# A change to a kernel

A Trainium2 kernel in raw Bass. Each change is traced through the code before it is run; then its result is given, and at the end why.

## The inputs

From the reference program:

~~~python
D_MODEL = 1024
BATCH = 1
SEQ = 256
DEPTH = 2
SGU_CHUNK = 128
SGU_GROUPS = 4
SGU_WIDTH = 512
SGU_GROUP_W = SGU_WIDTH // SGU_GROUPS
SSM_WIDTH = 512
SSM_GROUP = 16
SSM_GROUPS = SSM_WIDTH // SSM_GROUP
SSM_STATE = 64
DT_MIN = 0.001
DT_MAX = 0.1
ATT_HEADS = 8
HEAD_DIM = 64
ATT_WIDTH = ATT_HEADS * HEAD_DIM
MOBA_BLOCK = 256
MOBA_TOPK = 3
Q_CHUNK = 128
N_BRANCH = 3
IN_COLS = 2 * SGU_WIDTH + SSM_WIDTH + 3 * ATT_WIDTH + N_BRANCH * D_MODEL
D_FF = -(-8 * D_MODEL // (3 * 256)) * 256
DN_ALPHA = (2 * DEPTH) ** 0.25
DN_BETA = (8 * DEPTH) ** -0.25
LN_EPS = 1e-5
NEG_INF = -1e30
DEPTH_2 = 1
CTX_LEN = 256
GRID_W = 64
H_M = 8
D_HM = 64
W_M = H_M * D_HM
H_R = 8
D_HR = 64
W_R = H_R * D_HR
MIX_W = W_M + W_R
W_LORA = 64
A_LORA = 64
G_LORA = 128
CONV_K = 3
CONV_CH = 2 * W_M + 3 * W_R
SECTION_WIDTHS = (W_M, W_M, W_R, W_R, W_R, W_M, W_M, 4 * H_M, W_LORA, W_LORA, A_LORA, G_LORA)
IN_COLS_2 = sum(SECTION_WIDTHS)
CHUNK = 64
N_GROUPS = 4
E_PER_GROUP = 8
def setup_inputs(seed=0):
    out = dict(first_inputs(seed))
    for name, value in second_inputs(seed + 1).items():
        if name != "x":
            out[name + "_2"] = value
    return out
def setup_inputs(seed=0):
    import zlib
    import numpy as np
    out = dict(_drawn_inputs(seed))
    spreads = {}
    factors = {'sgu_ln_g': 5.478,
     'sgu_ln_b': 7.02,
     'sgu_b': 4.491,
     'ssm_lambda_re': 64.0,
     'ssm_lambda_im': 28.896,
     'ssm_log_dt': 27.24,
     'ssm_b_re': 37.44,
     'ssm_b_im': 35.856,
     'ssm_c_re': 23.56,
     'ssm_c_im': 30.296,
     'glu_b': 25.149,
     'm_bias_i_2': 3.523,
     'm_norm_w_2': 3.095,
     'r_kk_2': 35.754,
     'r_ka_2': 3.331,
     'r_norm_w_2': 3.056,
     'r_norm_b_2': 14.485,
     'ln2_b_2': 2.823,
     'rt_g_b_2': 4.578,
     'rt_e_b_2': 12.711}
    for name, (base, spread) in spreads.items():
        noise = np.random.default_rng([zlib.crc32(name.encode()), seed]).standard_normal(out[name].shape)
        drawn = base * np.exp(spread * noise) if base else spread * noise
        out[name] = jnp.asarray(drawn.astype(out[name].dtype))
    for name, factor in factors.items():
        out[name] = (out[name] * factor).astype(out[name].dtype)
    return out
~~~

## The kernel

This version passes the check below. Parts that the changes do not touch are left out, as marked.

~~~python
import math
from contextlib import ExitStack
import numpy as np
import concourse.bass as bass
from concourse import mybir
ALU = mybir.AluOpType
ACT = mybir.ActivationFunctionType
AX_X = mybir.AxisListType.X
F32 = mybir.dt.float32
P = 128
D = 1024
DC = D // P
T = 256
TT = T // P
DEPTH = 2
BANK = 512
BANKS = 8
# ... lines 18 to 20 left out
HEADS = 8
HD = 64
# ... lines 23 to 27 left out
TWO_PI = 6.283185
MAGIC = 1.5 * 2.0 ** 23
# ... lines 30 to 44 left out
    return units + [None] * (-len(units) % SLOTS)
def layer_groups():
# ... lines 47 to 67 stand in the diff
        keys += [("br", x, i) for i in range(4)]
    keys += [("mo", tt, hf) for tt in range(TT) for hf in range(2)]
# ... lines 70 to 74 left out
def layer_closes():
    closes = {("ssm", 1): ("w_in", 2), ("v", 1): ("w_in", 1), ("u", 1): ("w_in", 0), ("q", 1): ("w_in", 3),
              ("k", 1): ("w_in", 4), ("av", 1): ("w_in", 5), ("glu", 1): ("glu_w", 0), ("br", 0, 3): ("w_a", 0),
              ("br", 1, 3): ("w_b", 0), ("br", 2, 3): ("w_c", 0)}
    closes |= {("gate", 2 * c + 1): ("w_in", 6 + c) for c in range(6)}
# ... lines 80 to 85 stand in the diff
        self.name, self.times, self.groups, self.units, self.closes = name, times, groups, units, closes
class Tickets:
    def __init__(self, phases, pick, n, counted=lambda ph, key: 1):
        self.at, base = {}, [0] * n
        for ph in phases:
            per = [0] * n
            keys = pick(ph)
            assert n == BANKS or ph.times == 1 or len(keys) % n == 0
            here = {}
            for i, key in enumerate(keys):
# ... lines 96 to 102 left out
    def value(self, key, it, ago=0):
# ... lines 104 to 106 left out
class Chain:
    def __init__(self, sem, base=0, it=0, per=0):
        self.sem, self.base, self.it, self.per, self.n = sem, base, it, per, 0
    def count(self):
        self.n += 1
        return self.it * self.per + (self.base + self.n)
    def end(self, times=1):
        assert times == 1 or self.per == self.n, f"a run of the body has {self.n} steps"
        return self.base + times * self.n
class Kit:
    def __init__(self, nc, ctx, phases, events):
# ... lines 118 to 128 left out
        sem = lambda name: ctx.enter_context(nc.semaphore(name))
        self.bank_filled = [sem(f"bank{b}_filled") for b in range(BANKS)]
        self.bank_drained = [sem(f"bank{b}_drained") for b in range(BANKS)]
# ... lines 132 to 135 left out
        self.sem = {name: sem(name) for name in events}
        self.psum = ctx.enter_context(nc.psum_tensor("psum", [P, BANKS, BANK], F32))
        self.slot = ctx.enter_context(nc.sbuf_tensor("ring", [P, SLOTS, SLOT], F32))
    def bank(self, key):
        return self.psum[:, self.banks.at[key][0], :]
    def full(self, key):
        return self.used_up(self.closes[key]) if key in self.closes else self.bank_filled[self.banks.at[key][0]]
    def full_count(self, key, it=0, ago=0):
        if key in self.closes:
            return self.ring.value(self.closes[key], it, ago)[1] + 1
        return self.fills.value(key, it, ago)[1]
    def empty(self, key):
        return self.bank_drained[self.banks.at[key][0]]
    def empty_count(self, key, it=0):
        return self.banks.value(key, it)[1]
    def drained_count(self, key, it=0, ago=0):
        return self.banks.value(key, it, ago)[1] + 1
    def used_up(self, key):
        return self.slot_used[self.ring.at[key][0]]
    def free_count(self, key, it=0):
# ... lines 156 to 158 left out
    def landed_count(self, key, it=0):
        _, first, per = self.landings.at[key]
# ... lines 161 to 165 left out
    def count(self, name, it=0, n=None):
        unit = 16 if name.startswith("dma_") else 1
        n = self.per[name] if n is None else n
        return it * (self.per[name] * unit) + n * unit
LAYER_EVENTS = dict(
    params_free=1, dma_params=29, dma_ln=4, x_in=4, dt_row=1, ssm_dt=1, ssm_angle=1, ssm_trig=1, ssm_bbar=1,
    angle=8, cos_sin=8, scanned=8, h_ready=8, y_gelu=4, glu_out=1,
# ... lines 173 to 175 left out
def layer_sync(sp, K, A):
    with sp.Fori(0, DEPTH) as l:
# ... lines 178 to 182 left out
        def load_in(c):
            sp.wait_ge(K.used_up(("w_in", c)), K.free_count(("w_in", c), l))
            sp.sem_inc(K.sync_steps, 1)
# ... lines 186 to 190 left out
        sp.sem_inc(K.sync_steps, 1)
# ... lines 192 to 210 left out
        for kind, c in list(filter(None, layer_units()))[2:]:
            if kind == "w_in":
                load_in(c)
            elif kind in src:
                sp.wait_ge(K.used_up((kind, c)), K.free_count((kind, c), l))
                sp.sem_inc(K.sync_steps, 1)
                weights = rows(src[kind])
                sp.dma_start(K.slot_like((kind, c), weights), weights).then_inc(K.landed((kind, c)), 16)
            elif kind == "w_out":
                if c == 0:
                    sp.wait_ge(K.empty(("y", 3)), K.drained_count(("y", 3), l))
                    sp.sem_inc(K.sync_steps, 1)
# ... lines 223 to 225 left out
                sp.sem_inc(K.sync_steps, 1)
                weights = rows(A["w_out"])[:, :, c * BANK:(c + 1) * BANK]
                sp.dma_start(K.slot_like((kind, c), weights), weights).then_inc(K.landed((kind, c)), 16)
            elif kind == "w13":
                sp.wait_ge(K.used_up((kind, c)), K.free_count((kind, c), l))
                sp.sem_inc(K.sync_steps, 1)
# ... lines 232 to 234 left out
            else:
                sp.wait_ge(K.used_up((kind, c)), K.free_count((kind, c), l))
                sp.sem_inc(K.sync_steps, 1)
                weights = rows(A["ffn_w2"])[:, c * W2_ROWS:min((c + 1) * W2_ROWS, FC), :]
                sp.dma_start(K.slot_like((kind, c), weights), weights).then_inc(K.landed((kind, c)), 16)
def layer_tensor(pe, K):
# ... lines 241 to 244 left out
    with pe.Fori(0, DEPTH) as l:
# ... lines 246 to 266 left out
        def tokens(name, unit, tiles=range(TT)):
            pe.wait_ge(K.landed(("w_in", unit)), K.landed_count(("w_in", unit), l))
            w = K.weights(("w_in", unit), DC, BANK)
            for tt in tiles:
                pe.wait_ge(K.empty((name, tt)), K.empty_count((name, tt), l))
                bank = K.bank((name, tt))
# ... lines 273 to 282 stand in the diff
            turned("xT", tt)
            tokens("v", 1, [tt])
        project("ssm", 2)
        pe.wait_ge(K.sem["dma_params"], K.count("dma_params", l))
        pe.wait_ge(K.empty(("vec", 0)), K.empty_count(("vec", 0), l))
        bank = K.bank(("vec", 0))
# ... lines 289 to 292 left out
        bank = K.bank(("wT", 0))
# ... lines 294 to 296 left out
        for i, nat in enumerate((K.c_nat_re, K.c_nat_im)):
# ... lines 298 to 302 left out
        project("u", 0)
        pe.wait_ge(K.sem["ssm_bbar"], K.count("ssm_bbar", l))
        for i, nat in enumerate((K.bbar_re, K.bbar_im)):
            pe.wait_ge(K.empty(("BT", i)), K.empty_count(("BT", i), l))
            bank = K.bank(("BT", i))
# ... lines 308 to 314 stand in the diff
                for i in range(2):
                    pe.wait_ge(K.empty(("BT", i)), K.drained_count(("BT", i), l))
                    pe.wait_ge(K.empty(("ssm", i)), K.drained_count(("ssm", i), l))
            for j in range(2):
                pe.wait_ge(K.empty(("bu", n, j)), K.empty_count(("bu", n, j), l))
            for i, w in enumerate((K.bT_re, K.bT_im)):
                for j in range(2):
                    rows = slice(32 * (j0 + j), 32 * (j0 + j) + 32)
                    ins = pe.matmul(pairs(K.bank(("bu", n, j)))[:, i, :], w[rows, b * P:(b + 1) * P], K.zssm[rows, b, :],
                                    start=True, stop=True)
                    if i == 1:
                        ins.then_inc(K.full(("bu", n, j)), 1)
        def state_outputs(b):
# ... lines 328 to 332 left out
            for half in range(2):
                pe.wait_ge(K.sem["h_ready"], K.count("h_ready", l, 2 * b + half + 1))
                for j in range(2):
# ... lines 336 to 345 stand in the diff
        for i in range(2):
            pe.wait_ge(K.empty(("mix", i)), K.empty_count(("mix", i), l))
            bank = pairs(K.bank(("mix", i)))
            bias = K.sgu_bias[0:1, 2 * i * P:(2 * i + 2) * P].rearrange("o (j t) -> o j t", j=2)
            pe.matmul(bank.rearrange("p j (a t) -> p j a t", a=TT), K.ones[0:1, 0:P],
                      bias.unsqueeze(2).broadcast_to([1, 2, TT, P]), start=True, stop=False)
# ... lines 352 to 357 left out
        def attend_scores(h):
# ... lines 359 to 362 left out
            pe.sem_inc(K.tensor_steps, 1)
# ... lines 364 to 369 left out
            for i, (bank, rows) in enumerate(two):
# ... lines 371 to 379 left out
        def attend_out(hp):
            pe.wait_ge(K.empty(("o", hp)), K.empty_count(("o", hp), l))
            bank = K.bank(("o", hp))
            for h in (2 * hp, 2 * hp + 1):
                pe.wait_ge(K.empty(("pT", h)), K.drained_count(("pT", h), l))
                if h == 0:
                    for i in range(TT):
                        pe.wait_ge(K.empty(("av", i)), K.drained_count(("av", i), l))
                    pe.sem_inc(K.tensor_steps, 1)
                out = bank[(h % 2) * HD:(h % 2) * HD + HD, 0:T]
                pe.matmul(out, K.av[:, 0, h * HD:(h + 1) * HD], K.probT[:, h % 2, 0:T], start=True, stop=False)
                ins = pe.matmul(out[:, P:T], K.av[:, 1, h * HD:(h + 1) * HD], K.probT[:, h % 2, T:T + P], start=False, stop=True)
            ins.then_inc(K.full(("o", hp)), 1)
# ... lines 393 to 395 left out
            channels(("gate",), n, w, K.xT, j0=2 * (n % 2))
# ... lines 397 to 412 stand in the diff
            for i in range(4):
# ... lines 414 to 417 left out
        attend_values(HEADS - 1)
# ... lines 419 to 423 left out
        attend_out(HEADS // 2 - 1)
        pe.wait_ge(K.empty(("o", HEADS // 2 - 1)), K.drained_count(("o", HEADS // 2 - 1), l))
# ... lines 426 to 429 left out
        pe.sem_inc(K.sem["params_free"], 1)
# ... lines 431 to 440 left out
        def up(c, tokens=slice(0, T), first=True, last=True):
            both = K.weights(("w13", c), 2 * DC, FFN_COLS)
            for i, name in enumerate(("f1", "f3")):
# ... lines 444 to 462 left out
        for key in banks:
# ... lines 464 to 487 left out
def layer_scalar(act, K):
    with act.Fori(0, DEPTH) as l:
        def drain(key, dst, fn=ACT.Copy, src=lambda bank: bank, **kw):
# ... lines 491 to 500 left out
        for i in range(2):
            drain(("ssm", i), K.zssm[:, 2 * i:2 * i + 2, :], src=pairs)
# ... lines 503 to 507 left out
        drain(("CT", 1), K.cT_im, src=blocks, scale=-1.0)
        act.wait_ge(K.sem["ssm_angle"], K.count("ssm_angle", l))
# ... lines 510 to 535 stand in the diff
            drain(("av", tt), K.av[:, tt, :])
        def turned(n):
# ... lines 538 to 540 left out
        for n in range(HEADS):
# ... lines 542 to 544 left out
            act.activation(K.prob[:, n % 2, 0:P], K.score[:, n % 2, 0:P], ACT.Exp, bias=K.negmax[:, n % 2, 0:1],
                           scale=HD ** -0.5, accum_out=K.rowsum[:, n % 2, 0:1])
# ... lines 547 to 560 stand in the diff
        K.link_act.end(DEPTH)
        turned(HEADS - 1)
        act.wait_ge(K.sem["y_gelu"], K.count("y_gelu", l))
        for i in range(2):
            act.wait_ge(K.full(("glu", i)), K.full_count(("glu", i), l))
            bank = pairs(K.bank(("glu", i)))
            for j in range(2):
                c = 2 * i + j
                ins = act.activation(K.zssm[:, c, :], bank[:, j, :], ACT.Sigmoid, bias=K.vec[:, 96 + WC + c:97 + WC + c])
            ins.then_inc(K.empty(("glu", i)), 1)
        attended(HEADS // 2 - 1)
# ... lines 572 to 582 left out
def layer_gpsimd(pool, K):
    with pool.Fori(0, DEPTH) as l:
        link = Chain(K.pool_done, 0, l, POOL_LINKS)
        pool.wait_ge(K.sem["dma_params"], K.count("dma_params", l))
        pool.sem_inc(link.sem, 1)
        link.count()
# ... lines 589 to 626 stand in the diff
            pool.wait_ge(link.sem, link.count())
# ... lines 628 to 635 stand in the diff
    with dve.Fori(0, DEPTH) as l:
        link = Chain(K.dve_done, 0, l, 0)
        link.per = K.dve_links
        V, sv = K.vec, K.sv
        tt_op, ts_op = dve.tensor_tensor, dve.tensor_scalar
# ... lines 641 to 644 left out
        dve.tensor_copy(V, K.bank(("vec", 0))[:, 0:P]).then_inc(K.empty(("vec", 0)), 1)
        dve.wait_ge(K.empty(("vec", 0)), K.drained_count(("vec", 0), l))
        re, im = V[:, 0:ST], V[:, 32:32 + ST]
# ... lines 648 to 654 left out
        ts_op(sv[:, 7, :], sv[:, 2, :], MAGIC, -MAGIC, ALU.add, ALU.add).then_inc(link.sem, 1)
        dve.wait_ge(link.sem, link.count())
        tt_op(sv[:, 3, :], sv[:, 2, :], sv[:, 7, :], ALU.subtract).then_inc(link.sem, 1)
# ... lines 658 to 660 left out
        ts_op(sv[:, 7, :], sv[:, 4, :], MAGIC, -MAGIC, ALU.add, ALU.add).then_inc(link.sem, 1)
        dve.wait_ge(link.sem, link.count())
        tt_op(sv[:, 4, :], sv[:, 4, :], sv[:, 7, :], ALU.subtract).then_inc(K.sem["ssm_angle"], 1)
# ... lines 664 to 690 left out
        tt_op(sv[:, 9, :], sv[:, 9, :], sv[:, 10, :], ALU.subtract).then_inc(link.sem, 1)
# ... lines 692 to 695 left out
        tmp = K.dve_tmp[:, 0, :].rearrange("p (t h) -> p t h", h=32)
# ... lines 697 to 700 left out
        tt_op(K.bbar_re, K.bbar_re, tmp, ALU.subtract).then_inc(link.sem, 1)
# ... lines 702 to 707 left out
        def stats(src, mv, st, n):
# ... lines 709 to 711 left out
            dve.sem_inc(link.sem, 1)
# ... lines 713 to 716 left out
            dve.wait_ge(K.empty(("v", tt)), K.drained_count(("v", tt), l))
            stats(K.v_ln[:, tt, :], K.v_mv[:, tt, :], K.bn, 1)
# ... lines 719 to 725 stand in the diff
            b_re, b_im = both[:, :, 0:T], both[:, :, T:2 * T]
            c, s = (split(a, 2) for a in (c, s))
            t = t.rearrange("p a (j t) -> p a j t", j=2)
            tt_op(t[:, 0, :], b_re, c, ALU.mult).then_inc(link.sem, 1)
# ... lines 730 to 741 stand in the diff
                dve.wait_ge(K.sem["h_ready"], K.count("h_ready", l, n - 1))
            for j in range(2):
                r = K.decay[:, 2 * n + j:2 * n + j + 1].broadcast_to([P, T])
                cols = slice(j * T, (j + 1) * T)
# ... lines 746 to 758 stand in the diff
            bank = K.bank(("mix", i)).rearrange("p (k n) -> p k n", k=2)
            tt_op(K.uT[:, 2 * i:2 * i + 2, :], K.uT[:, 2 * i:2 * i + 2, :], bank, ALU.mult).then_inc(K.empty(("mix", i)), 1)
        for n in range(HEADS):
# ... lines 762 to 766 left out
            slope = 2.0 ** (-8.0 * (n + 1) / HEADS)
# ... lines 768 to 771 left out
            dve.wait_ge(link.sem, link.count())
# ... lines 773 to 790 stand in the diff
            dve.wait_ge(K.full(("br", x, i)), K.full_count(("br", x, i), l))
            m = K.merged[:, 2 * i:2 * i + 2, :]
            out = m if x == 0 else pairs(K.dve_tmp[:, i % 2, :])
# ... lines 794 to 809 left out
        tt_op(K.y_g, K.y_g, K.zssm, ALU.mult).then_inc(K.sem["glu_out"], 1)
# ... lines 811 to 813 left out
        def norm(name, key, row, done):
            for tt in range(TT):
# ... lines 816 to 825 left out
                dve.scalar_tensor_tensor(out=x, in0=x, scalar=K.x_mv[:, tt, 0:1], in1=K.ln_rows[:, row, :],
                                         op0=ALU.subtract, op1=ALU.mult).then_inc(link.sem, 1)
# ... lines 828 to 867 left out
    keys = [("bvec", 0)]
# ... lines 869 to 893 left out
    keys = [("vt", i) for i in range(CHUNKS // 2)]
# ... lines 895 to 924 left out
    keys = [(k, hp) for k in ("ym", "yv") for hp in range(HP)]
# ... lines 926 to 939 left out
    keys = [("xg1", 0), ("first", 0), ("first", 1), ("in1", 0), ("putT1", 0), ("hidT1", 0), ("down1", 0)]
# ... lines 941 to 944 left out
    keys = [("in", 0), ("xg", 0), ("xg", 1), ("hidT", 0), ("in", 1), ("down", 0), ("hidT", 1), ("putT", 0), ("down", 1)]
# ... lines 946 to 1009 left out
def mid_tensor(pe, K):
# ... lines 1011 to 1017 left out
    def strips(c, key, unit):
        pe.wait_ge(K.landed(unit), K.landed_count(unit))
        w = K.weights(unit, DC, BANK)
        pe.wait_ge(K.empty(key), K.empty_count(key))
        bank = K.bank(key)
# ... lines 1023 to 1035 left out
    bank = K.bank(("bvec", 0))
# ... lines 1037 to 1068 left out
    bank = K.bank(("lw", 0))
    product(bank, [(w[:, kc, 32:160], K.hsT[:, kc, :]) for kc in range(DC)], ("lw", 0))
    pe.wait_ge(K.empty(("la", 0)), K.empty_count(("la", 0)))
    bank = K.bank(("la", 0))
    product(bank[0:64, :], [(w[:, kc, 160:224], K.hsT[:, kc, :]) for kc in range(DC)], ("la", 0))
    pe.wait_ge(K.empty(("lg", 0)), K.empty_count(("lg", 0)))
    bank = K.bank(("lg", 0))
    product(bank[:, 0:T], [(w[:, kc, 224:352], K.hsT[:, kc, T:]) for kc in range(DC)], ("lg", 0))
    def all_tokens(name, unit):
        pe.wait_ge(K.landed(("w2in", unit)), K.landed_count(("w2in", unit)))
# ... lines 1079 to 1083 left out
    def latents(name, unit):
        pe.wait_ge(K.landed(("w2in", unit)), K.landed_count(("w2in", unit)))
# ... lines 1086 to 1098 left out
        bank = K.bank(("al", c))
# ... lines 1100 to 1109 left out
        bank = K.bank(("gl", i))
# ... lines 1111 to 1128 left out
        bank = K.bank(("mv", i))
# ... lines 1130 to 1134 left out
        bank = K.bank(("bs", i))
# ... lines 1136 to 1141 left out
        row, key = ("late_row", i), ("late_col", i)
# ... lines 1143 to 1147 left out
    bank = K.bank(("gT", 0))
# ... lines 1149 to 1176 left out
        bank = K.bank(("em", hp))
# ... lines 1178 to 1211 left out
        bank = K.bank((mean, hp))
# ... lines 1213 to 1216 left out
        bank = K.bank((var, hp))
# ... lines 1218 to 1223 left out
def mid_scalar(act, K):
    link = Chain(K.act_done, K.act_base)
    def drain(key, dst, fn=ACT.Copy, n=BANK, parts=slice(None), src=lambda b: b, **kw):
# ... lines 1227 to 1229 left out
    bank = K.bank(("bvec", 0))
# ... lines 1231 to 1249 left out
    for s in range(2):
        for q in (0, 2):
            act.wait_ge(K.full(("hT", s, q)), K.full_count(("hT", s, q)))
            bank = K.bank(("hT", s, q))
            for j in range(2):
                kc = 2 * q + j
                ins = act.activation(K.hsT[:, kc, s * T:(s + 1) * T], bank[:, j * T:(j + 1) * T], ACT.Identity,
                                     scale=K.mod[:, 0, DC + kc, 1 - s:2 - s], bias=K.mod[:, 0, kc, 1 - s:2 - s])
            ins.then_inc(K.empty(("hT", s, q)), 1)
    act.wait_ge(K.sem["gate_x"], K.count("gate_x"))
    for z in range(ZS):
        r = slice(Z0 * z, Z0 * z + HH)
        act.activation(K.row_t[r, :], K.lf_row[r, :], ACT.Abs).then_inc(link.sem, 1)
        act.wait_ge(link.sem, link.count())
        act.activation(K.row_t[r, :], K.row_t[r, :], ACT.Exp, scale=-1.0).then_inc(link.sem, 1)
# ... lines 1265 to 1270 left out
    def centre(name, i, base, dst, n):
        act.wait_ge(K.full((name, i)), K.full_count((name, i)))
        bank = K.bank((name, i))
        if n == 1:
            act.activation(dst[:, i, :], bank, ACT.Copy, scale=K.taps[:, 4, base + i:base + i + 1]).then_inc(K.sem[name + "_center"], 1)
            return
        for j in range(2):
            c = 2 * i + j
            act.activation(dst[:, c, :], bank[:, j * T:(j + 1) * T], ACT.Copy,
                                    scale=K.taps[:, 4, base + c:base + c + 1]).then_inc(K.sem[name + "_center"], 1)
# ... lines 1281 to 1321 left out
    for hp in range(HP):
        for z in range(ZS):
            for hh in range(2):
# ... lines 1325 to 1329 left out
                for s in range(SB):
                    ins = act.activation(K.st[:, hh, z, s, :], bank[:, z * T:(z + 1) * T], ACT.Exp,
                                         bias=K.g_col[:, s, Z0 * z + h:Z0 * z + h + 1])
# ... lines 1333 to 1362 left out
    link = Chain(K.pool_done, K.pool_base)
# ... lines 1364 to 1399 left out
    K.pool_base = link.base + link.n
# ... lines 1401 to 1407 left out
    link = Chain(K.dve_done, K.dve_base)
    tt_op, ts_op, stt = dve.tensor_tensor, dve.tensor_scalar, dve.scalar_tensor_tensor
# ... lines 1410 to 1451 left out
    bank = K.bank(("lif", 0))
# ... lines 1453 to 1488 left out
        bank = K.bank(key)
# ... lines 1490 to 1577 left out
        bank = K.bank(("bs", i)).rearrange("p (k n) -> p k n", k=2)
# ... lines 1579 to 1622 left out
    K.dve_base = link.base + link.n
# ... lines 1624 to 1646 left out
def by_pair(bank, n=P):
    return bank[:, 0:HP * n].rearrange("p (u n) -> p u n", u=HP)
def by_two(bank, n=2):
# ... lines 1650 to 1658 left out
        bank = by_pair(K.bank(key), n * CH)
# ... lines 1660 to 1665 left out
        for key in keys:
# ... lines 1667 to 1672 left out
        key = ("m", c, z)
        pe.wait_ge(K.empty(key), K.empty_count(key))
        bank = by_two(K.bank(key))
# ... lines 1676 to 1681 left out
        t, key = K.wkv[z], ("t1", c, z)
        pe.wait_ge(K.empty(key), K.empty_count(key))
        bank = by_two(K.bank(key))
# ... lines 1685 to 1690 left out
        key = ("vt", i)
        pe.wait_ge(K.empty(key), K.empty_count(key))
        bank = by_two(K.bank(key))
# ... lines 1694 to 1806 left out
        act.activation(t.p_inv, cum, ACT.Exp, scale=DECAY_SCALE).then_inc(K.sem["decay"], 1)
# ... lines 1808 to 1848 left out
    tt_op, stt = dve.tensor_tensor, dve.scalar_tensor_tensor
# ... lines 1850 to 1854 left out
        before, upto = (p[:, :, 0:CH], p[:, :, 1:CH + 1]) if z == 0 else (p[:, :, 1:CH + 1], p[:, :, 0:CH])
# ... lines 1856 to 1863 left out
        key = ("mr", c, z)
# ... lines 1865 to 1878 left out
        key = ("nr", c, z)
# ... lines 1880 to 1883 left out
        t, key = K.wkv[z], ("gr", c, z)
# ... lines 1885 to 1910 left out
        t, key, last = K.wkv[z], grown_by(n, c, z), grown_by(n - 1, c, z)
# ... lines 1912 to 1943 left out
    link = Chain(K.pool_done, K.pool_base)
# ... lines 1945 to 1964 left out
    pool.iota(K.rank, pattern=[[-1, EXPERTS]], base=EXPERTS, channel_multiplier=0, allow_small_or_imprecise_dtypes=True).then_inc(link.sem, 1)
# ... lines 1966 to 1977 left out
    K.pool_base = link.base + link.n
# ... lines 1979 to 1988 left out
    for unit in tail_units():
# ... lines 1990 to 2002 left out
    for unit, sources in (("in", (A["ex_gate_2"], A["ex_up_2"])), ("down", (A["ex_down_2"],))):
# ... lines 2004 to 2019 left out
        bank = K.bank(("out2", tt, hf))
# ... lines 2021 to 2035 left out
        bank = K.bank(("rt", tt))
# ... lines 2037 to 2060 left out
    for key in (("pos", 0), ("pos", 1), ("total", 0)):
# ... lines 2062 to 2079 left out
def tail_scalar(act, K):
# ... lines 2081 to 2093 left out
    for tt in range(TT):
# ... lines 2095 to 2098 left out
        for i in range(2):
# ... lines 2100 to 2102 left out
            for c in range(4):
                kc = 4 * i + c
                ins = act.activation(K.h2T[:, kc, tt * P:(tt + 1) * P], bank[:, c, :], ACT.Identity,
                                     scale=K.mod[:, 1, DC + kc, 0:1], bias=K.mod[:, 1, kc, 0:1])
# ... lines 2107 to 2113 left out
    for tt in range(TT):
        for hf in range(2):
            act.wait_ge(K.full(("h2", tt, hf)), K.full_count(("h2", tt, hf)))
            half = K.x_hat[:, tt, :].rearrange("t (k p) -> t p k", k=DC)[:, hf * (P // 2):(hf + 1) * (P // 2), :]
# ... lines 2118 to 2138 left out
def tail_vector(dve, K):
    link = Chain(K.dve_done, K.dve_base)
    tt_op, ts_op, stt = dve.tensor_tensor, dve.tensor_scalar, dve.scalar_tensor_tensor
# ... lines 2142 to 2144 left out
    dve.sem_inc(K.sem["y_ready"], 4)
# ... lines 2146 to 2165 left out
    for tt in range(TT):
# ... lines 2167 to 2183 left out
        ts_op(K.x_hat[:, tt, :], K.x_tok[:, tt, :], K.x_mv2[:, tt, 0:1], K.x_std2[:, tt:tt + 1], ALU.subtract, ALU.mult).then_inc(K.sem["x4"], 1)
# ... lines 2185 to 2187 left out
    K.dve_base = link.base + link.n
def route(dve, K, link, tt):
    tt_op, ts_op, stt = dve.tensor_tensor, dve.tensor_scalar, dve.scalar_tensor_tensor
    dve.wait_ge(K.full(("rt", tt)), K.full_count(("rt", tt)))
    bank = K.bank(("rt", tt))
# ... lines 2193 to 2207 left out
    ts_op(t[:, 0:G], lg, s[:, 2:3], None, ALU.subtract).then_inc(link.sem, 1)
# ... lines 2209 to 2230 left out
    tt_op(s[:, 1:2], s[:, 2:3], s[:, 4:5], ALU.subtract).then_inc(K.sem["rt_exp"], 1)
    dve.wait_ge(K.sem["route"], K.count("route", 0, tt + 1))
def route_weights(dve, K, link, tt):
    tt_op, ts_op = dve.tensor_tensor, dve.tensor_scalar
# ... lines 2235 to 2244 left out
def plan(dve, K, link):
    tt_op, ts_op, stt = dve.tensor_tensor, dve.tensor_scalar, dve.scalar_tensor_tensor
# ... lines 2247 to 2260 left out
    tt_op(blocks, blocks, its, ALU.subtract).then_inc(link.sem, 1)
# ... lines 2262 to 2264 left out
    tt_op(first, ends, blocks, ALU.subtract).then_inc(link.sem, 1)
# ... lines 2266 to 2268 left out
    stt(out=first, in0=first, scalar=1.0, in1=its, op0=ALU.add, op1=ALU.subtract).then_inc(link.sem, 1)
# ... lines 2270 to 2286 left out
    tt_op, ts_op = dve.tensor_tensor, dve.tensor_scalar
# ... lines 2288 to 2298 left out
def pair_sync(sp, K, A):
    sp.wait_ge(K.sem["planned"], K.count("planned"))
    blocks = block_count(sp, K)
    with sp.Fori(0, PAIRS) as i, sp.If(i * 2 < blocks):
        for j in range(2):
            e = sp.value_load(K.block_expert[0:1, bass.ds(i * 2 + j, 1)], min_val=0, max_val=EXPERTS - 1)
            for unit, sources in (("pair_in", (A["ex_gate_2"], A["ex_up_2"])), ("pair_down", (A["ex_down_2"],))):
                sp.wait_ge(K.used_up((unit, j)), K.free_count((unit, j), i))
                sp.sem_inc(K.sync_steps, 1)
                for a, dst in zip(sources, K.pair_w[unit, j]):
                    k = a.shape[2] // P
                    weights = a[0, bass.ds(e, 1)].rearrange("a (p k) n -> p (a k) n", k=k)
                    sp.dma_start(dst.rearrange("p (k n) -> p k n", k=k), weights).then_inc(K.landed((unit, j)), 16)
# ... lines 2312 to 2314 left out
def pair_tensor(pe, K):
# ... lines 2316 to 2327 left out
    bank = K.bank(("xg1", 0))
# ... lines 2329 to 2337 left out
    bank = K.bank(("in1", 0))
# ... lines 2339 to 2361 left out
    bank = K.bank(("down1", 0))
# ... lines 2363 to 2375 left out
    with pe.Fori(0, PAIRS) as i, pe.If(i * 2 < blocks):
# ... lines 2377 to 2386 left out
        def hidden_turned(j):
# ... lines 2388 to 2390 left out
            pe.sem_inc(K.tensor_steps, 1)
# ... lines 2392 to 2493 left out
def pair_vector(dve, K):
    link = Chain(K.place_done)
# ... lines 2496 to 2500 left out
    K.dve_base = more.base + more.n
# ... lines 2502 to 2504 left out
    dve.tensor_scalar(K.place, K.place, float(PLACES), None, ALU.subtract).then_inc(link.sem, 1)
# ... lines 2506 to 2513 left out
    dve.sem_inc(K.empty(("in1", 0)), 1)
# ... lines 2515 to 2520 left out
    dve.sem_inc(K.empty(("down1", 0)), 1)
# ... lines 2522 to 2532 left out
    with dve.Fori(0, PAIRS) as i, dve.If(i * 2 < blocks):
        link = Chain(K.place_done, FIRST_LINKS, i, PLACE_LINKS)
        weigh(dve, K, link, 2 * PLACES, "weighted")
        def hidden(j):
# ... lines 2537 to 2540 left out
            dve.sem_inc(K.empty(("in", j)), 1)
        def out(j):
# ... lines 2543 to 2547 left out
            dve.sem_inc(K.empty(("down", j)), 1)
# ... lines 2549 to 2553 left out
        dve.tensor_scalar(K.place, K.place, 2.0 * PLACES, None, ALU.subtract).then_inc(link.sem, 1)
# ... lines 2555 to 2563 left out
        dve.sem_inc(link.sem, 1)
        link.count()
def finish_vector(dve, K):
    link = Chain(K.dve_done, K.dve_base)
# ... lines 2568 to 2595 left out
def layer_tiles(K, tile):
    K.x_tok, K.xT = tile(TT, D), tile(DC, T)
    K.uT, K.v_ln, K.zssm, K.y_g, K.oT, K.av = (tile(WC, T) for _ in range(6))
    K.v_ln = K.v_ln.rearrange("p a b -> p (a b)").rearrange("p (a b) -> p a b", a=TT)
    K.av = K.av.rearrange("p a b -> p (a b)").rearrange("p (a b) -> p a b", a=TT)
    at = tile.at
    K.qT, K.kT = tile(WC, T), tile(WC, T)
    tile.at = at
    K.merged = tile(DC, T)
    at = tile.at
    K.hT = tile(FC, T)
    tile.at = at
    K.gates = tile(3 * DC, T)
    K.bT_re, K.bT_im = tile(BANK), tile(BANK)
    K.cT_re, K.cT_im = tile(WC, P), tile(WC, P)
    K.b_nat_re, K.b_nat_im = tile(ST, 32), tile(ST, 32)
    K.c_nat_re, K.c_nat_im = tile(WC, P), tile(WC, P)
    K.w_nat, K.wT = tile(WC, P), tile(WC, P)
    K.vrows, K.vec, K.dtrow, K.sgu_bias = tile(P), tile(P), tile(2), tile(W5)
    K.v_gain, K.v_bias = (K.oT.rearrange("p a b -> p (a b)")[:, i * W5:(i + 1) * W5] for i in range(2))
    K.sv, K.decay = tile(11, ST), tile(ST)
    K.v_mv, K.v_std, K.x_mv, K.x_std, K.bn = tile(TT, 2), tile(TT), tile(TT, 2), tile(TT), tile(2, 6)
    K.score, K.prob, K.probT = tile(2, 3 * P), tile(2, 3 * P), tile(2, 3 * P)
    K.negmax, K.rowsum = tile(2, 2), tile(2, 2)
    K.dve_tmp = tile(4, BANK)
    K.silu = K.dve_tmp[:, 2:4, :]
# ... lines 2622 to 2632 stand in the diff
        self.nk = tile(HP * 3, CH).rearrange("p (u n) t -> p u n t", u=HP)
        self.kr = tile(HP * 5, CH).rearrange("p (u n) t -> p u n t", u=HP)
        self.wu, self.gr = (tile(HP * 2, CH).rearrange("p (u n) t -> p u n t", u=HP) for _ in range(2))
# ... lines 2636 to 2669 left out
    K.head_ones, K.head_mean, K.masks, K.one, K.vec2 = tile(P), tile(P), tile(2 * ZS, CH), tile(CH), tile(P)
    K.masks = K.masks.rearrange("p (z n) t -> p z n t", z=ZS)
# ... lines 2672 to 2738 left out
def constants(pool, K):
# ... lines 2740 to 2744 left out
    for credit in K.bank_drained + K.slot_used:
        pool.sem_inc(credit, 1)
# ... lines 2747 to 2750 left out
    pool.sem_inc(K.sem["params_free"], 1)
# ... lines 2752 to 2766 left out
DVE_LINKS, ACT_LINKS, POOL_LINKS = 118, 8, 67
def program(nc, A, out):
# ... lines 2769 to 2774 left out
    with ExitStack() as ctx:
        sem = lambda name: ctx.enter_context(nc.semaphore(name))
        K = Kit(nc, ctx, phases, LAYER_EVENTS | MID_EVENTS | CHUNK_EVENTS | TAIL_EVENTS | ONE_EVENTS | PAIR_EVENTS)
        K.setup_done, K.dve_done, K.act_done, K.pool_done = map(sem, ("setup_done", "dve_done", "act_done", "pool_done"))
# ... lines 2779 to 2792 left out
        def _(sp):
# ... lines 2794 to 2804 left out
        def _(pool):
# ... lines 2806 to 2810 left out
        def _(act):
# ... lines 2812 to 2818 left out
        def _(pe):
# ... lines 2820 to 2826 left out
        def _(dve):
            for landed in (K.dma_x, K.dma_x_2):
                dve.wait_ge(landed, 16)
                dve.sem_inc(K.sem["x_in"], 2)
# ... lines 2831 to 2851 left out
~~~

## The check

Each version is built for the chip and then run in the instruction-level simulator with its race detector on. The run must end, and the outputs must be finite and agree with the reference within bounds. A version can fail by a data race, a semaphore race, a deadlock, NaN or inf, wrong values, a read of memory that it has not written, or a refusal by the build. The simulator fills memory that was never written with NaN and refuses most reads of bytes that still belong to an earlier tile.

## Change 1, to the kernel above

~~~diff
--- before.py
+++ after.py
@@ -47,21 +47,23 @@
     keys = [("xT", 0), ("xT", 1), ("v", 0), ("xT", 2), ("xT", 3), ("v", 1)] + [("ssm", i) for i in range(2)]
     keys += [("vec", 0), ("wT", 0), ("CT", 0), ("CT", 1)] + [("u", i) for i in range(2)]
     keys += [("BT", 0), ("BT", 1)]
-    keys += [("q", i) for i in range(2)]
-    keys += [None] * (len(keys) % BANKS == BANKS - 1) + [("bu", 0, c) for c in range(2)]
-    keys += [("k", i) for i in range(2)] + [("av", i) for i in range(2)]
+    def states(n):
+        return [None] * (len(keys) % BANKS == BANKS - 1) + [("bu", n, c) for c in range(2)]
+    for n, key in enumerate((("q", 0), ("q", 1), ("k", 0))):
+        keys += [key]
+        keys += states(n)
+    keys += [("k", 1)] + [("av", i) for i in range(2)]
     keys += [("mix", i) for i in range(2)]
     for n in range(HEADS):
         keys += [("sc", n), ("sc", n + 1)] if n % 2 == 0 else []
-        if n < 7:
-            keys += [None] * (len(keys) % BANKS == BANKS - 1) + [("bu", n + 1, c) for c in range(2)]
+        if n < HEADS - AHEAD:
+            keys += states(n + AHEAD)
         keys += [("gate", g) for g in GATES_WITH[n]]
         if n > 0:
             keys += [("pT", n - 1)]
-        if n % 2 == 1:
+        if n % 2 == 0:
+            keys += [("o", n // 2 - 1)] if n > 0 else []
             keys += [("y", n // 2)]
-        elif n > 0:
-            keys += [("o", n // 2 - 1)]
     keys += [("br", 0, i) for i in range(4)] + [("pT", HEADS - 1)]
     keys += [("glu", i) for i in range(2)] + [("o", HEADS // 2 - 1)]
     for x in (2, 1):
@@ -80,6 +82,7 @@
     closes |= {("mo", TT - 1, hf): ("w_out", hf) for hf in range(2)}
     closes |= {("f3", c): ("w13", c) for c in range(FFN_UNITS)}
     return closes | {("f2", TT - 1, 1): ("w2", W2_UNITS - 1)}
+AHEAD = 3
 GATES_WITH = [[0], [1, 2], [3], [4, 5], [6], [7, 8], [9], [10, 11]]
 class Phase:
     def __init__(self, name, times, groups, units, closes):
@@ -273,10 +276,10 @@
                 for kc in range(DC):
                     ins = pe.matmul(bank, K.xT[:, kc, tt * P:(tt + 1) * P], w[:, kc, :], start=kc == 0, stop=kc == DC - 1)
                 ins.then_inc(K.full((name, tt)), 1)
-        def project(name, unit):
+        def project(name, unit, halves=range(2)):
             pe.wait_ge(K.landed(("w_in", unit)), K.landed_count(("w_in", unit), l))
             w = K.weights(("w_in", unit), DC, BANK)
-            for i in range(2):
+            for i in halves:
                 channels((name,), i, w, K.xT)
         for tt in range(TT):
             turn("x_in", "xT", tt)
@@ -308,7 +311,7 @@
             for b in range(WC):
                 ins = pe.transpose(bank[:, b * P:(b + 1) * P], nat[:, 4 * b:4 * b + 4, :].rearrange("p t h -> p (t h)"), ident)
             ins.then_inc(K.full(("BT", i)), 1)
-        project("q", 3)
+        project("q", 3, [0])
         def state_inputs(n):
             b, j0 = n // 2, 2 * (n % 2)
             if n == 0:
@@ -336,10 +339,14 @@
                     jj = 2 * half + j
                     for i, (w, h) in enumerate(((K.cT_re, K.h_re), (K.cT_im, K.h_im))):
                         ins = pe.matmul(bank[jj * 32:jj * 32 + 32, 0:T], w[:, b, jj * 32:jj * 32 + 32],
-                                        h[:, half, j * T:(j + 1) * T], start=i == 0, stop=i == 1)
+                                        h[:, (2 * b + half) % 3, j * T:(j + 1) * T], start=i == 0, stop=i == 1)
             ins.then_inc(K.full(("y", b)), 1)
         state_inputs(0)
-        project("k", 4)
+        project("q", 3, [1])
+        state_inputs(1)
+        project("k", 4, [0])
+        state_inputs(2)
+        project("k", 4, [1])
         tokens("av", 5)
         pe.wait_ge(K.sem["v_ready"], K.count("v_ready", l))
         pe.wait_ge(K.empty(("wT", 0)), K.drained_count(("wT", 0), l))
@@ -397,16 +404,16 @@
         for n in range(HEADS):
             if n % 2 == 0:
                 attend_scores(n)
-            if n < 7:
-                state_inputs(n + 1)
+            if n < HEADS - AHEAD:
+                state_inputs(n + AHEAD)
             for g in GATES_WITH[n]:
                 gates(g)
             if n > 0:
                 attend_values(n - 1)
-            if n % 2 == 1:
+            if n % 2 == 0:
+                if n > 0:
+                    attend_out(n // 2 - 1)
                 state_outputs(n // 2)
-            elif n > 0:
-                attend_out(n // 2 - 1)
         def branch(x, name):
             pe.wait_ge(K.landed((name, 0)), K.landed_count((name, 0), l))
             w = K.weights((name, 0), WC, D)
@@ -510,26 +517,27 @@
         act.activation(K.decay, K.sv[:, 1, :], ACT.Exp)
         act.activation(K.sv[:, 5, :], K.sv[:, 3, :], ACT.Sin, scale=TWO_PI)
         act.activation(K.sv[:, 6, :], K.sv[:, 4, :], ACT.Sin, scale=TWO_PI).then_inc(K.sem["ssm_trig"], 1)
+        def rotation(n):
+            act.wait_ge(K.sem["angle"], K.count("angle", l, n + 1))
+            if n >= 3:
+                act.wait_ge(K.sem["h_ready"], K.count("h_ready", l, n - 2))
+            angle = K.angle[:, n % 2, :]
+            act.activation(K.sin[:, n % 3, :], angle, ACT.Sin, scale=TWO_PI)
+            act.activation(angle, angle, ACT.Abs).then_inc(K.link_act.sem, 1)
+            act.wait_ge(K.link_act.sem, K.link_act.count())
+            act.activation(K.cos[:, n % 3, :], angle, ACT.Sin, scale=-TWO_PI, bias=K.half_pi).then_inc(K.sem["cos_sin"], 1)
+        K.link_act = Chain(K.act_done, 0, l, ACT_LINKS)
         for i in range(2):
+            rotation(i)
             drain(("u", i), K.uT[:, 2 * i:2 * i + 2, :], ACT.Gelu_apprx_tanh, src=pairs)
         for i, dst in enumerate((K.bT_re, K.bT_im)):
             act.wait_ge(K.full(("BT", i)), K.full_count(("BT", i), l))
             act.activation(dst, K.bank(("BT", i)), ACT.Copy).then_inc(K.empty(("BT", i)), 1)
         act.wait_ge(K.sem["v_var"], K.count("v_var", l))
         act.activation(K.v_std, K.v_mv[:, :, 1], ACT.Sqrt).then_inc(K.sem["v_std"], 1)
+        rotation(2)
         for i in range(2):
             drain(("q", i), K.qT[:, 2 * i:2 * i + 2, :], src=pairs)
-        def rotation(n):
-            act.wait_ge(K.sem["angle"], K.count("angle", l, n + 1))
-            if n >= 2:
-                act.wait_ge(K.sem["h_ready"], K.count("h_ready", l, n - 1))
-            act.activation(K.sin[:, n % 2, :], K.angle, ACT.Sin, scale=TWO_PI)
-            act.activation(K.angle, K.angle, ACT.Abs).then_inc(K.link_act.sem, 1)
-            act.wait_ge(K.link_act.sem, K.link_act.count())
-            act.activation(K.cos[:, n % 2, :], K.angle, ACT.Sin, scale=-TWO_PI, bias=K.half_pi).then_inc(K.sem["cos_sin"], 1)
-        K.link_act = Chain(K.act_done, 0, l, ACT_LINKS)
-        rotation(0)
-        rotation(1)
         for i in range(2):
             drain(("k", i), K.kT[:, 2 * i:2 * i + 2, :], src=pairs)
         for tt in range(TT):
@@ -547,14 +555,14 @@
             act.activation(K.prob[:, n % 2, P:3 * P], K.score[:, n % 2, P:3 * P], ACT.Exp,
                                     bias=K.negmax[:, n % 2, 1:2], scale=HD ** -0.5,
                                     accum_out=K.rowsum[:, n % 2, 1:2]).then_inc(K.sem["exped"], 1)
+            if n < HEADS - AHEAD:
+                rotation(n + AHEAD)
             for g in GATES_WITH[n]:
                 drain(("gate", g), K.gates[:, 2 * g:2 * g + 2, :], ACT.Sigmoid, src=pairs)
             if n > 0:
                 turned(n - 1)
             if n > 0 and n % 2 == 0:
                 attended(n // 2 - 1)
-            if n < 6:
-                rotation(n + 2)
             if n % 2 == 1:
                 act.wait_ge(K.empty(("y", n // 2)), K.drained_count(("y", n // 2), l))
                 act.activation(K.y_g[:, n // 2, :], K.zssm[:, n // 2, :], ACT.Gelu_apprx_tanh).then_inc(K.sem["y_gelu"], 1)
@@ -589,38 +597,39 @@
         pool.affine_select(out=K.w_nat, in_=K.w_nat, compare_op=ALU.is_ge, fill=0.0, base=0,
                                     pattern=[[0, WC], [-1, P]], channel_multiplier=1).then_inc(K.sem["tril"], 1)
         def angles(n):
-            if n:
-                pool.wait_ge(K.sem["cos_sin"], K.count("cos_sin", l, n))
-            out = K.angle.rearrange("p (j t) -> p j t", j=2)
+            if n >= 2:
+                pool.wait_ge(K.sem["cos_sin"], K.count("cos_sin", l, n - 1))
+            angle = K.angle[:, n % 2, :]
+            out = angle.rearrange("p (j t) -> p j t", j=2)
             pool.tensor_tensor(out, K.token.unsqueeze(1).broadcast_to([P, 2, T]),
                                     K.sv[:, 3, 2 * n:2 * n + 2].unsqueeze(2).broadcast_to([P, 2, T]), ALU.mult).then_inc(link.sem, 1)
             pool.wait_ge(link.sem, link.count())
             pool.sem_inc(link.sem, 1)
             link.count()
-            pool.tensor_scalar(K.pool_tmp[:, 0, :], K.angle, MAGIC, -MAGIC, ALU.add, ALU.add).then_inc(link.sem, 1)
+            pool.tensor_scalar(K.pool_tmp[:, 0, :], angle, MAGIC, -MAGIC, ALU.add, ALU.add).then_inc(link.sem, 1)
             pool.wait_ge(link.sem, link.count())
-            pool.tensor_tensor(K.angle, K.angle, K.pool_tmp[:, 0, :], ALU.subtract).then_inc(K.sem["angle"], 1)
+            pool.tensor_tensor(angle, angle, K.pool_tmp[:, 0, :], ALU.subtract).then_inc(K.sem["angle"], 1)
             pool.wait_ge(K.sem["angle"], K.count("angle", l, n + 1))
         def turn_back(n):
             pool.wait_ge(K.sem["scanned"], K.count("scanned", l, n + 1))
-            if n >= 2:
-                pool.wait_ge(K.full(("y", (n - 2) // 2)), K.full_count(("y", (n - 2) // 2), l))
-            c, s, t = K.cos[:, n % 2, :], K.sin[:, n % 2, :], K.pool_tmp
+            if n >= 3:
+                pool.wait_ge(K.full(("y", (n - 3) // 2)), K.full_count(("y", (n - 3) // 2), l))
+            c, s, t = K.cos[:, n % 3, :], K.sin[:, n % 3, :], K.pool_tmp
             pool.tensor_tensor(t[:, 0, :], K.g_re[:, n % 2, :], c, ALU.mult).then_inc(link.sem, 1)
             pool.wait_ge(link.sem, link.count())
             pool.tensor_tensor(t[:, 1, :], K.g_im[:, n % 2, :], s, ALU.mult).then_inc(link.sem, 1)
             pool.wait_ge(link.sem, link.count())
-            pool.tensor_tensor(K.h_re[:, n % 2, :], t[:, 0, :], t[:, 1, :], ALU.subtract).then_inc(link.sem, 1)
+            pool.tensor_tensor(K.h_re[:, n % 3, :], t[:, 0, :], t[:, 1, :], ALU.subtract).then_inc(link.sem, 1)
             pool.wait_ge(link.sem, link.count())
             pool.tensor_tensor(t[:, 0, :], K.g_re[:, n % 2, :], s, ALU.mult).then_inc(link.sem, 1)
             pool.wait_ge(link.sem, link.count())
             pool.tensor_tensor(t[:, 1, :], K.g_im[:, n % 2, :], c, ALU.mult).then_inc(link.sem, 1)
             pool.wait_ge(link.sem, link.count())
-            pool.tensor_tensor(K.h_im[:, n % 2, :], t[:, 0, :], t[:, 1, :], ALU.add).then_inc(K.sem["h_ready"], 1)
+            pool.tensor_tensor(K.h_im[:, n % 3, :], t[:, 0, :], t[:, 1, :], ALU.add).then_inc(K.sem["h_ready"], 1)
             pool.wait_ge(K.sem["h_ready"], K.count("h_ready", l, n + 1))
         pool.wait_ge(K.sem["ssm_angle"], K.count("ssm_angle", l))
-        angles(0)
-        angles(1)
+        for n in range(AHEAD):
+            angles(n)
         pool.wait_ge(K.sem["v_norm"], K.count("v_norm", l))
         for tt in range(TT):
             pool.tensor_tensor(K.v_ln[:, tt, :], K.v_ln[:, tt, :], K.v_gain, ALU.mult).then_inc(link.sem, 1)
@@ -628,8 +637,8 @@
             ins = pool.tensor_tensor(K.v_ln[:, tt, :], K.v_ln[:, tt, :], K.v_bias, ALU.add)
         ins.then_inc(K.sem["v_ready"], 1)
         for n in range(8):
-            if n < 6:
-                angles(n + 2)
+            if n < HEADS - AHEAD:
+                angles(n + AHEAD)
             turn_back(n)
         link.end(DEPTH)
 def layer_vector(dve, K):
@@ -719,7 +728,9 @@
         ts_op(K.v_mv[:, :, 1], K.v_mv[:, :, 1], LN_EPS, None, ALU.add).then_inc(K.sem["v_var"], 1)
         def scan(n):
             dve.wait_ge(K.sem["cos_sin"], K.count("cos_sin", l, n + 1))
-            c, s, t = K.cos[:, n % 2, :], K.sin[:, n % 2, :], K.dve_tmp
+            if n:
+                dve.wait_ge(K.sem["scanned"], K.count("scanned", l, n))
+            c, s, t = K.cos[:, n % 3, :], K.sin[:, n % 3, :], K.dve_tmp
             dve.wait_ge(K.full(("bu", n, 0)), K.full_count(("bu", n, 0), l))
             dve.wait_ge(K.full(("bu", n, 1)), K.full_count(("bu", n, 1), l))
             both = K.psum[:, K.banks.at["bu", n, 0][0]:K.banks.at["bu", n, 0][0] + 2, :]
@@ -730,12 +741,12 @@
             dve.wait_ge(link.sem, link.count())
             tt_op(t[:, 1, :], b_im, s, ALU.mult).then_inc(link.sem, 1)
             dve.wait_ge(link.sem, link.count())
-            tt_op(t[:, 3, :], b_re, s, ALU.mult).then_inc(K.empty(("bu", n, 0)), 1)
+            tt_op(t[:, 3, :], b_re, s, ALU.mult)
             tt_op(t[:, 2, :], b_im, c, ALU.mult).then_inc(K.empty(("bu", n, 1)), 1)
             tt_op(t[:, 0, :], t[:, 0, :], t[:, 1, :], ALU.add).then_inc(link.sem, 1)
             dve.wait_ge(link.sem, link.count())
-            for i in range(2):
-                dve.wait_ge(K.empty(("bu", n, i)), K.drained_count(("bu", n, i), l))
+            dve.wait_ge(K.empty(("bu", n, 1)), K.drained_count(("bu", n, 1), l))
+            dve.sem_inc(K.empty(("bu", n, 0)), 1)
             tt_op(t[:, 2, :], t[:, 2, :], t[:, 3, :], ALU.subtract).then_inc(link.sem, 1)
             dve.wait_ge(link.sem, link.count())
             if n >= 2:
@@ -746,13 +757,14 @@
                 dve.tensor_tensor_scan(K.g_re[:, n % 2, cols], r, t[:, 0, j, :], 0.0, ALU.mult, ALU.add)
                 ins = dve.tensor_tensor_scan(K.g_im[:, n % 2, cols], r, t[:, 2, j, :], 0.0, ALU.mult, ALU.add)
             ins.then_inc(K.sem["scanned"], 1)
-        scan(0)
         dve.wait_ge(K.sem["v_std"], K.count("v_std", l))
         dve.reciprocal(K.v_std, K.v_std).then_inc(link.sem, 1)
         dve.wait_ge(link.sem, link.count())
         for tt in range(TT):
             ins = ts_op(K.v_ln[:, tt, :], K.v_ln[:, tt, :], K.v_mv[:, tt, 0:1], K.v_std[:, tt:tt + 1], ALU.subtract, ALU.mult)
         ins.then_inc(K.sem["v_norm"], 1)
+        for n in range(AHEAD):
+            scan(n)
         for i in range(2):
             dve.wait_ge(K.empty(("u", i)), K.drained_count(("u", i), l))
             dve.wait_ge(K.full(("mix", i)), K.full_count(("mix", i), l))
@@ -773,18 +785,18 @@
             dve.tensor_reduce(K.negmax[:, b, 1:2], K.score[:, b, P:3 * P], AX_X, ALU.max).then_inc(link.sem, 1)
             dve.wait_ge(link.sem, link.count())
             ts_op(K.negmax[:, b, :], K.negmax[:, b, :], -HD ** -0.5, None, ALU.mult).then_inc(K.sem["neg_max"], 1)
-            if n < 7:
-                scan(n + 1)
+            if n < HEADS - AHEAD:
+                scan(n + AHEAD)
+            if n % 2 == 1:
+                c = n // 2
+                dve.wait_ge(K.full(("y", c)), K.full_count(("y", c), l))
+                dve.scalar_tensor_tensor(out=K.zssm[:, c, :], in0=K.zssm[:, c, :], scalar=V[:, 96 + c:97 + c],
+                                                   in1=K.bank(("y", c))[:, 0:T], op0=ALU.mult, op1=ALU.add).then_inc(K.empty(("y", c)), 1)
             dve.wait_ge(K.sem["exped"], K.count("exped", l, n + 1))
             dve.reciprocal(K.rowsum[:, b, :], K.rowsum[:, b, :]).then_inc(link.sem, 1)
             dve.wait_ge(link.sem, link.count())
             ts_op(K.prob[:, b, 0:P], K.prob[:, b, 0:P], K.rowsum[:, b, 0:1], None, ALU.mult)
             ts_op(K.prob[:, b, P:3 * P], K.prob[:, b, P:3 * P], K.rowsum[:, b, 1:2], None, ALU.mult).then_inc(K.sem["probs"], 1)
-            if n % 2 == 1:
-                c = n // 2
-                dve.wait_ge(K.full(("y", c)), K.full_count(("y", c), l))
-                dve.scalar_tensor_tensor(out=K.zssm[:, c, :], in0=K.zssm[:, c, :], scalar=V[:, 96 + c:97 + c],
-                                                   in1=K.bank(("y", c))[:, 0:T], op0=ALU.mult, op1=ALU.add).then_inc(K.empty(("y", c)), 1)
         pairs = lambda bank: bank.rearrange("p (k n) -> p k n", k=2)
         def gated(x, i):
             dve.wait_ge(K.empty(("gate", 4 * x + i)), K.drained_count(("gate", 4 * x + i), l))
@@ -2622,11 +2634,12 @@
     at = tile.at
     K.ln_rows = tile(4, D)
     tile.at = at
-    K.cos, K.sin, K.g_re, K.g_im = (tile(2, BANK) for _ in range(4))
-    K.h_re, K.h_im = tile(2, BANK), tile(2, BANK)
+    K.cos, K.sin = tile(3, BANK), tile(3, BANK)
+    K.g_re, K.g_im = tile(2, BANK), tile(2, BANK)
+    K.h_re, K.h_im = tile(3, BANK), tile(3, BANK)
     K.bbar_re, K.bbar_im = (h.rearrange("p a b -> p (a b)")[:, 0:ST * 32].rearrange("p (a b) -> p a b", a=ST)
                             for h in (K.h_re, K.h_im))
-    K.angle, K.pool_tmp = tile(BANK), tile(2, BANK)
+    K.angle, K.pool_tmp = tile(2, BANK), tile(2, BANK)
 class Wkv:
     def __init__(self, tile):
         self.x = tile(HP * 16, CH).rearrange("p (u n) t -> p u n t", u=HP)
~~~

### Trace

1. Hunks, in order.
 - `layer_groups`: bank order; `states(n)` pads and places pairs ("bu", n, 0..1); y moves to even n, after o.
 - `AHEAD = 3`.
 - `project` gains `halves`; q and k are issued by half.
 - `state_outputs`: h slot `(2 * b + half) % 3`.
 - PE prologue: state_inputs 0, 1, 2 between projections. PE loop: inputs n+3, `state_outputs(n // 2)` at even n.
 - ACT: `rotation` moved up, cos/sin in 3 slots, angle in 2.
 - Pool: `angles` in 2 slots, three ahead; `turn_back` writes h in 3 slots.
 - DVE: `scan` waits on scanned, releases bu0 later; scans 0..2 follow v_norm; y drain precedes the exped wait.
 - Tiles: cos, sin, h_re, h_im 3×512; angle 2×512.

2. Bank order. Positions 0..15 run to BT1, so q0=16 (bank 0), bu0=17,18 (1,2), q1=19 (3), bu1=20,21 (4,5), k0=22 (6). Then the length is 23, 23%8=7, one None, bu2=24,25 (0,1), k1=26 (2), av=27,28 (3,4), mix=29,30 (5,6), sc0=31 (7), sc1=32 (0), bu3=33,34 (1,2), gate0=35 (3), y0=36 (4). PE issues q[0], inputs 0, q[1], inputs 1, k[0], inputs 2, k[1], av: the same order.
 Later: bu4=37,38 (5,6), pT0=41, sc2,3=42,43 (2,3), bu5=44,45 (4,5), o0=48, y1=49 (1), bu6=50,51 (2,3), bu7=57,58 (1,2), y2=62 (6), y3=71 (7), pT6=74, br0 from 75. No pair straddles bank 7 to 0. The old list also puts br0 at 75 with one None, so everything after keeps its bank. How `Tickets` treats None is left out, but it received one before too.

3. Does the prologue lock up? bu1 needs u0, u1 drained. ACT does `rotation(i)` before each u drain; rotation(0) and (1) need angle 1 and 2, which Pool gives after ssm_angle with no cos_sin wait for n<2. angles(2) waits cos_sin 1, rotation(0)'s increment. rotation(2) then goes before the q drains.
 bu2 needs q0 drained (ACT, after rotation 2) and bu0 half 0 drained by scan(0). scan(0) follows v_std, which ACT gives after the BT drains, before rotation(2); PE has issued BT by then. scan(2) waits h_ready 1: Pool does angles 0..2, v_norm (now before the scans on DVE), angles(3) (cos_sin 2), turn_back(0). No edge returns to PE. mix0 and mix1 need scan(1) and the k0 drain. The prologue runs through.

4. Loop, n=0: inputs 3 need bu2 half 1 and k1 drained, both available. y0 needs h_ready 2: turn_back(1) after angles(4), which waits cos_sin 3, rotation(2). On DVE scan(3) needs cos_sin 4; ACT's rotation(3) comes after exp 0 and needs h_ready 1 and angle 4. Fine.
 n=3: inputs 6 need banks 2,3, last held by sc2, sc3; sc3 is read at the top of DVE trip 3, before scan(6). DVE trip 2 needs only bu5, cos_sin 6, h_ready 4: turn_back(3) waits scanned 4 and y0 full, issued by PE at n=0. No cycle.
 n=4: inputs 7 need y1 drained, in DVE trip 3, before its exped wait; y1 was issued at n=2 after attend_out(0), which needs only probs 2 and ACT's turned(1).
 n=6: y3 needs h_ready 8; turn_back(7) waits `("y", (n - 3) // 2)` = y2, issued at n=4. DVE trip 7 drains y3, and pT7 (79, bank 7) follows it.

5. Can moving the y drain ahead of exped starve anything? Trips 1, 3, 5, 7 take y0..y3, issued by PE at n=0, 2, 4, 6. y1 depends on probs 2, y2 on probs 4, y3 on probs 6, each from an earlier DVE trip. The write to zssm[:, c] follows PE's reads of that block through bu, scan, h_ready and y.

6. Are the three-slot buffers overwritten early? rotation(n) waits h_ready n-2, so turn_back(n-3) is over, and scan(n-3) before it. turn_back(3) and (4) overwrite h 0 and 1: wait y0 full. turn_back(5) overwrites h 2: `(5 - 3) // 2` = 1, y1, which reads 2 and 3. turn_back(7) overwrites h 4: y2. State 7 itself is read from slot 7%3=1, matching the writer.
 angle: angles(n) waits cos_sin n-1, meaning rotation(n-2), the slot's last user. g stays in two slots under the wait on h_ready n-1.

7. Layer 1 reuse. bbar is the first 512 floats of h_re and h_im, slot 0, read by the BT transposes. turn_back(0) follows scan(0), bu0, and PE's wait for BT drained. DVE rewrites bbar after draining y3, which read slots 0 and 1. Rotations of layer 1 write cos/sin over `K.ln_rows`, but they follow angle, which follows ssm_angle from DVE after layer 0's norms. The ln load's own lines are left out; a wait for y3 drained is printed at w_out 0, after every reader of cos and g. ln_rows (4096 floats) now covers cos, sin, g_re, all idle then.

8. scan's release. `t[:, 3, :]` no longer increments. Both banks are read by b_re and b_im, so the old release of bu0 after t3 came before t2 had read that bank; the new `dve.sem_inc(K.empty(("bu", n, 0)), 1)` follows the wait on t2's increment. Is t3 complete then? The Trainium skill's VectorE page says the next op does not start until the pipe empties, yet warns that this is no visibility fence for a following reader. Here the subtract reads t2 and t3 after a semaphore wait on the later t2, and after the t0 link wait too. That closes it.
 scan(1) and (2) now run back to back over dve_tmp; the added wait on scanned n holds t0 until the previous scans finish.

9. Link counts. rotation still adds one each, eight in all, ACT_LINKS 8. angles and turn_back keep their increments, so 67 holds; scan adds and drops no link increment, so 118 holds. `K.link_act` is created before the first rotation call. The second `project` call waits the same landing, and the slot stays held because ("q", 1) and ("k", 1) close it.

10. Legality and space. New slices are SBUF operands of unchanged shapes; Pool touches no PSUM. Growth is 5×512 floats, 10 KiB per partition. The printed layer tiles sum to 39138 floats, about 153 KiB; SLOTS and SLOT and the other tiles' extent are left out, so the total cannot be formed. This remains a small refusal risk.

11. No fault found. The riskiest access is turn_back's overwrite of h slots while PE still needs them, closed by the wait on y((n-3)//2) full; next is dve_tmp across back-to-back scans, closed by the wait on scanned. The forecast is a pass, with unseen SBUF room as the main reserve.

Verdict before the run: it passes the check (chance of passing: 86 in 100).

### Result

The version passed the check. It also gave the right result on a Trainium2 chip.

## Why change 1 passed

A near version failed with a data race:

~~~text
PsumBankConflict: PSUM bank conflict (core 0): PE WRITE(psum) and the earlier DVE READ(psum) both use PSUM bank 1, partitions 0-31, and nothing orders them: the earlier instruction is DVE instruction #43 and engine PE is only synchronized with DVE instructions through #42.
Prior Instruction I-9017 : DVE TensorTensor out=[dt.float32@arena_set+28771:[[40856, 128], [1, 512]]] in=[dt.float32@psum_set+768:[[4096, 128], [512, 2], [1, 256]], dt.float32@arena_set+29795:[[40856, 128], [1, 512]]] op=AluOpType.mult  update:S[bank2_drained]++1
[cut]
~~~

From that version to this one:

~~~diff
--- before.py
+++ after.py
@@ -742,10 +742,10 @@
             tt_op(t[:, 1, :], b_im, s, ALU.mult).then_inc(link.sem, 1)
             dve.wait_ge(link.sem, link.count())
-            tt_op(t[:, 3, :], b_re, s, ALU.mult).then_inc(K.empty(("bu", n, 0)), 1)
+            tt_op(t[:, 3, :], b_re, s, ALU.mult)
             tt_op(t[:, 2, :], b_im, c, ALU.mult).then_inc(K.empty(("bu", n, 1)), 1)
             tt_op(t[:, 0, :], t[:, 0, :], t[:, 1, :], ALU.add).then_inc(link.sem, 1)
             dve.wait_ge(link.sem, link.count())
-            for i in range(2):
-                dve.wait_ge(K.empty(("bu", n, i)), K.drained_count(("bu", n, i), l))
+            dve.wait_ge(K.empty(("bu", n, 1)), K.drained_count(("bu", n, 1), l))
+            dve.sem_inc(K.empty(("bu", n, 0)), 1)
             tt_op(t[:, 2, :], t[:, 2, :], t[:, 3, :], ALU.subtract).then_inc(link.sem, 1)
             dve.wait_ge(link.sem, link.count())
~~~

The delicate place is the early release of the ("bu", n, 0) bank in `scan`. `b_re` and `b_im` each span both banks of the pair, so `t[:, 2, :]` still reads the first bank after `t[:, 3, :]`. In the near version, `t[:, 3, :]` incremented that bank's drained semaphore.

The message names the unordered read as DVE #43: a multiply starting at psum offset 768, covering the upper halves of banks 1 and 2, that updates `bank2_drained`. That is `tt_op(t[:, 2, :], b_im, c, ALU.mult)`. PE was synchronized only through #42, likely the `t[:, 3, :]` multiply. The PE instruction is cut; the new bank order makes ("bu", 2, 1), position 25, the likely writer: it takes bank 1 straight after ("bu", 0, 0), position 17, and `state_inputs(2)` waits on little else from DVE.

This version waits for ("bu", n, 1) drained, which is the increment on `t[:, 2, :]`, and only then runs `dve.sem_inc(K.empty(("bu", n, 0)), 1)`.

The old kernel had the same early release. There bank 2, held by ("bu", 0, 0), passed next to ("sc", 0), and PE's wait on `v_ready` came first; DVE ran `scan(0)` before the `v_norm` that leads to it. The rule on two engines in one bank and quadrant is the Trainium skill's PSUM page; the message reports its breach.

The trace in hindsight. The forecast was right. Step 8 decided it: it saw that the old release preceded the last read of that bank, and quoted the `sem_inc` that repairs the order. Step 11 then ranks the h slots and dve_tmp as riskiest and leaves this place out.

Step 4 is false twice, harmlessly. "DVE trip 2 needs only bu5, cos_sin 6, h_ready 4": the trip also waits `exped` 3, and `scan(5)` waits scanned 5. attend_out(0) "needs only probs 2 and ACT's turned(1)": it also waits for its own bank empty and both av banks drained.

The result settles step 10's open space total and step 2's handling of None. Step 7's ln load and the attention waits rested on left-out lines.

To carry over. When a reordering gives a PSUM bank a new next user, check that what releases the bank comes only after the last instruction that reads it is complete, for example an increment on that instruction or one behind a wait on it, especially where operands span two banks and each bank has its own release.
